# A change to a kernel

A Trainium2 kernel in raw Bass. Each change is traced through the code before it is run; then its result is given, and at the end why.

## The inputs

From the reference program:

~~~python
D_MODEL = 1024
BATCH = 1
SEQ = 512
DEPTH = 1
N_META = 16
CHUNK = 128
PAD_FRONT = CHUNK - N_META
D_MIX = D_MODEL
RET_HEADS = 4
RET_DK = D_MIX // 2 // RET_HEADS
RET_DV = D_MIX // 2 // RET_HEADS
MLSTM_HEADS = 4
MLSTM_DH = D_MIX // 2 // MLSTM_HEADS
CONV_K = 5
N_EXPERTS = 16
EC_CAPACITY = 2
D_FF = 128 * ((8 * D_MODEL // 3 + 127) // 128)
ROPE_BASE = 10000.0
EPS = 1e-6
NEG = -1e30
RET_QK = RET_HEADS * RET_DK
RET_V = RET_HEADS * RET_DV
ML_W = MLSTM_HEADS * MLSTM_DH
N_GATES = 4 * MLSTM_HEADS
PROJ_SIZES = (RET_QK, RET_QK, RET_V, RET_V, ML_W, ML_W, ML_W, ML_W, N_GATES)
PROJ_COLS = sum(PROJ_SIZES)
SPLIT_AT = tuple(int(s) for s in np.cumsum(PROJ_SIZES)[:-1])
N_MEM = 256
SSD_D_INNER = D_MODEL
SSD_HEAD_DIM = 64
SSD_HEADS = SSD_D_INNER // SSD_HEAD_DIM
SSD_GROUPS = 4
SSD_HEADS_PER_GROUP = SSD_HEADS // SSD_GROUPS
SSD_STATE = 128
SSD_CONV = 4
SSD_CHUNK = 128
SSD_CONV_DIM = SSD_D_INNER + 2 * SSD_GROUPS * SSD_STATE
DIL_HEADS_PER_GROUP = 4
def setup_inputs(seed=0):
    out = dict(first_inputs(seed))
    for name, value in second_inputs(seed + 1).items():
        if name != "x":
            out[name + "_2"] = value
    return out
def setup_inputs(seed=0):
    import zlib
    import numpy as np
    out = dict(_drawn_inputs(seed))
    spreads = {}
    factors = {'conv_b': 3.337,
     'dil_q_norm_w_2': 6.268,
     'dil_k_norm_w_2': 6.015,
     'mem_norm_w_2': 5.351,
     'mem_q_norm_w_2': 7.268,
     'mem_k_norm_w_2': 5.875,
     'ssd_conv_b_2': 8.0,
     'ssd_d_2': 8.0,
     'ssd_norm_w_2': 5.457,
     'norm_ffn_w_2': 3.942}
    for name, (base, spread) in spreads.items():
        noise = np.random.default_rng([zlib.crc32(name.encode()), seed]).standard_normal(out[name].shape)
        drawn = base * np.exp(spread * noise) if base else spread * noise
        out[name] = jnp.asarray(drawn.astype(out[name].dtype))
    for name, factor in factors.items():
        out[name] = (out[name] * factor).astype(out[name].dtype)
    return out
~~~

## The kernel

This version passes the check below. Parts that the changes do not touch are left out, as marked.

~~~python
from contextlib import ExitStack, contextmanager
import concourse.bass as bass
from concourse import mybir
ALU = mybir.AluOpType
ACT = mybir.ActivationFunctionType
F32 = mybir.dt.float32
I32 = mybir.dt.int32
U32 = mybir.dt.uint32
F32R = mybir.dt.float32r
AX_X = mybir.AxisListType.X
P = 128
D = 1024
KD = D // P
SEQ = 512
# ... lines 15 to 17 left out
EPS = 1e-6
NEG = -1e30
NT = SEQ // P
X_TILES = [(i, P, META + P * i) for i in range(NT)]
META_TILE = (NT, META, 0)
ALL_TILES = X_TILES + [META_TILE]
BY_POSITION = [META_TILE] + X_TILES
HEADS = 4
# ... lines 26 to 41 left out
class Stage:
# ... lines 43 to 49 left out
    def sb(self, name, shape, dt=F32, side="left"):
        return self.stack.enter_context(self.nc.sbuf_tensor(f"{self.name}_{name}", shape, dt, side=side,
                                                            align_bytes=MATMUL_ALIGN if dt == F32R else 32))
    def ps(self, name, shape, dt=F32):
        return self.stack.enter_context(self.nc.psum_tensor(f"{self.name}_{name}", shape, dt))
    def sem(self, name):
        return self.nc.alloc_semaphore(f"{self.name}_{name}")
# ... lines 57 to 61 left out
    before = nc.snapshot_sems()
    yield
    free_semaphores(nc, before)
class InOrder:
    def __init__(self, eng, sem):
        self.eng, self.sem, self.n = eng, sem, 0
    def issue(self, ins):
        self.n += 1
        ins.then_inc(self.sem, 1)
    def settle(self):
        self.eng.wait_ge(self.sem, self.n)
    def __call__(self, ins):
        self.issue(ins)
        self.settle()
def load(nc, name, pairs):
    with Stage(nc, name) as st:
        landed = st.sem("landed")
        with nc.Block() as block:
            @block.sync
            def _(sp):
                for dst, src in pairs:
                    sp.dma_start(dst, src).then_inc(landed, 16)
                sp.wait_ge(landed, 16 * len(pairs))
def normalise(nc, name, x, tiles, gain_col, ident, xT, gain_row=None, kept=None, feed=None, prime=False, loads=(), late_loads=(),
              ahead=None, tile_product=None, gain_in=None, tile_loads=None, side_loads=()):
# ... lines 87 to 89 left out
        ssq = st.sb("ssq", [P, n_tiles])
# ... lines 91 to 93 left out
        scaled = st.sb("scaled", [P, 2, D]) if kept is None else None
        gained = st.sb("gained", [P, 2, KD, P]) if split and kept is None else None
        turned = st.ps("turned", [P, 2, D])
        x_in = [st.sem(f"x_in{n}") for n in range(n_tiles if tile_loads else 0)]
        gain_done, high_done = st.sem("gain_done"), st.sem("high_done")
        cleared, squared, inverted, rooted = (st.sem(s) for s in ("cleared", "squared", "inverted", "rooted"))
        scale_done, turn_done, evac_done = st.sem("scale_done"), st.sem("turn_done"), st.sem("evac_done")
        dve_order, loaded, late_in, side_in = (st.sem(s) for s in ("dve_order", "loaded", "late_in", "side_in"))
        def turned_of(n):
            return turned[:, n % 2, :].rearrange("p (k c) -> p k c", k=KD)[:, :, 0:tiles[n][1]]
# ... lines 104 to 182 left out
                def apply_gain(n):
                    rows = tiles[n][1]
                    if n == 0 and side_loads:
                        dve.wait_ge(side_in, 16 * len(side_loads))
                    dve.wait_ge(turn_done, n + 1)
                    if n >= 2 and split:
                        dve.wait_ge(evac_done, n - 1)
                    gain = gain_col.unsqueeze(2).broadcast_to([P, KD, rows])
                    dve.tensor_tensor(to_split(n), turned_of(n), gain, ALU.mult).then_inc(gain_done, 1)
# ... lines 192 to 215 left out
                def _(pool):
                    feed.pool(pool)
# ... lines 218 to 268 left out
        self.col, self.rows, self.parts, self.tokens, self.after = col, rows, parts, tokens, after
# ... lines 270 to 273 left out
def added_chunks(w, source, x, tiles):
    return [(w[:, :, n * 256:(n + 1) * 256], source, token_jobs(
        tiles, 256, lambda nc, i, r, ps, n=n: nc.vector.tensor_tensor(
# ... lines 277 to 284 left out
def project(nc, name, chunks, wide=256, k_max=KD):
# ... lines 286 to 290 left out
    for _, job in jobs:
# ... lines 292 to 295 left out
        high = st.sb("high", [P, 2, k_max, wide], F32R)
        low = st.sb("low", [P, 2, k_max, wide], F32R)
# ... lines 298 to 312 left out
            def _(sp):
                for c, (w, _, _) in enumerate(chunks):
                    if c >= 2:
                        sp.wait_ge(low_done, c - 1)
                    sp.dma_start(slot_of(raw, c), w).then_inc(raw_in[c % 2], 16)
# ... lines 318 to 358 left out
            def _(act):
                def split(c):
                    act.wait_ge(raw_in[c % 2], 16 * (c // 2 + 1))
                    act.copy(slot_of(high, c), slot_of(raw, c)).then_inc(high_done, 1)
                split_and_take_out(act, "act", split)
            @block.vector
            def _(dve):
                def split(c):
                    dve.wait_ge(high_done, c + 1)
                    dve.tensor_tensor(slot_of(low, c), slot_of(raw, c), slot_of(high, c).bitcast(F32),
                                      ALU.subtract).then_inc(low_done, 1)
                split_and_take_out(dve, "dve", split)
SIDES = 3
class Feed:
    def __init__(self, nc, st, name, chunks, banks=3, wide=256, k_max=KD, pause=(), lead=0, side=(NT, 256),
                 dve_first=False, ring=None, primed=False, offset=0, kept=None):
        self.nc, self.chunks, self.banks, self.dve_first = nc, chunks, banks, dve_first
        self.jobs = [(c, job) for c, (_, _, js, *_) in enumerate(chunks) for job in js]
        self.first, self.last = {}, {}
        for n, (c, _) in enumerate(self.jobs):
# ... lines 379 to 382 left out
        for n, (_, job) in enumerate(self.jobs):
# ... lines 384 to 388 left out
        self.lag = banks - 1
# ... lines 390 to 392 left out
        self.n_chunks, self.ticks = len(chunks), self.when[-1] + banks + 3
        self.begin = self.end = 0
        self.at = {"pe": 0, "act": 0, "dve": 0, "pool": 0, "sp": 0}
# ... lines 396 to 402 left out
        self.raw, self.high, self.low = ring
# ... lines 404 to 428 left out
    def allot(self, ticks):
        assert all(a == self.end for a in self.at.values()), self.at
        self.begin, self.end = self.end, min(self.end + ticks, self.ticks)
    def allot_to(self, tick):
        self.allot(max(0, tick + self.lead - self.end))
    def run_to(self, tick, extra=None, first=None):
        self.run(max(0, tick + self.lead - self.end), extra, first=first)
# ... lines 436 to 438 left out
        self.at[engine] = max(self.at[engine], stop)
# ... lines 440 to 445 left out
        kp, nk, cols = self.chunks[c][0].shape
# ... lines 447 to 460 left out
    def sp(self, sp, r=0, rounds=1):
# ... lines 462 to 556 left out
    def dve(self, dve, r=0, rounds=1):
        for t in self.share("dve", r, rounds):
            self.take_out(dve, "dve", self.job_at.get(t - self.lag))
            self.follow(dve, "dve", t)
# ... lines 561 to 565 left out
    def pool(self, pool, r=0, rounds=1):
        for t in self.share("pool", r, rounds):
            for c in range(1 if self.primed else 0, self.splits()):
                if t == self.split_tick(c) and not (c == 0 and self.dve_first):
                    owner, at = self.chunk(c)
                    pool.wait_ge(owner.high_done, at + 1)
                    pool.tensor_tensor(owner.slot_of(owner.low, at), owner.slot_of(owner.raw, at),
                                       owner.slot_of(owner.high, at).bitcast(F32), ALU.subtract
                                       ).then_inc(owner.low_done, 1)
    def wait_for(self, engine, n):
        eng, count = self.place[n]
        engine.wait_ge(self.taken[eng], count)
    def run(self, ticks=None, extra=None, last=None, first=None):
# ... lines 579 to 581 left out
            def _(sp):
                if extra is not None:
                    extra(sp)
                self.sp(sp)
                if last is not None:
                    last(sp)
            @block.scalar
            def _(act):
                self.act(act)
            @block.vector
            def _(dve):
                if first is not None:
                    first(dve)
                self.dve(dve)
            @block.gpsimd
            def _(pool):
                self.pool(pool)
            @block.tensor
            def _(pe):
                self.pe(pe)
    def load(self, name, pairs, ticks, before=None):
        landed = self.nc.alloc_semaphore(name + "_landed")
# ... lines 604 to 611 left out
def split_of(st, name, shape, side="left"):
# ... lines 613 to 618 left out
            def _(act):
                for src, (high, _) in pairs:
                    act.copy(high, src).then_inc(high_done, 1)
            @block.vector
            def _(dve):
                for n, (src, (high, low)) in enumerate(pairs):
                    dve.wait_ge(high_done, n + 1)
                    dve.tensor_tensor(low, src, high.bitcast(F32), ALU.subtract).then_inc(low_done, 1)
                dve.wait_ge(low_done, len(pairs))
# ... lines 628 to 630 left out
    for n, (i, rows, _) in enumerate(tiles):
        order.issue(dve.bn_stats(stats[:rows, h * n_t + n, :], y[:rows, i, part]))
    order.settle()
    for n, (i, rows, _) in enumerate(tiles):
# ... lines 635 to 641 left out
    for n, (i, rows, _) in enumerate(tiles):
# ... lines 643 to 651 left out
    scale = float(P) ** -0.5
# ... lines 653 to 673 left out
        landed, trig_in, rot_half, rotated, abs_done, soft_done, arg_done = (
            st.sem(s) for s in ("landed", "trig_in", "rot_half", "rotated", "abs_done", "soft_done", "arg_done"))
        exp_done, decay_ready, scored, weighted_ready, mix_done, mix_out = (
            st.sem(s) for s in ("exp_done", "decay_ready", "scored", "weighted_ready", "mix_done", "mix_out"))
        var_ready, root_ready, dve_order, act_order = (
            st.sem(s) for s in ("var_ready", "root_ready", "dve_order", "act_order"))
# ... lines 680 to 694 left out
            def _(pool):
                feed.pool(pool)
# ... lines 697 to 829 left out
        turned = st.ps("turned", [P, len(ALL_TILES), 16])
        moved, abs_done, soft_done, rows_done, turn_done, copied, stored, dve_order, act_order = (
            st.sem(s) for s in ("moved", "abs_done", "soft_done", "rows_done", "turn_done", "copied", "stored",
                                "dve_order", "act_order"))
# ... lines 834 to 879 left out
            def _(pool):
                feed.pool(pool)
# ... lines 882 to 893 left out
            def _(sp):
                for g in range(4):
                    sp.dma_start(gates[:, g, :], gates16[g * HEADS:(g + 1) * HEADS, :]).then_inc(moved, 16)
                feed.sp(sp, 0, 2)
                sp.wait_ge(rows_done, 1)
                sp.dma_start(scratch, top[:, :, :]).then_inc(stored, 16)
                feed.sp(sp, 1, 2)
                sp.wait_ge(stored, 16)
def clear(nc, name, aps, value=0.0):
    with Stage(nc, name) as st:
        done = st.sem("done")
        with nc.Block() as block:
            @block.vector
            def _(dve):
                for ap in aps:
                    dve.memset(ap, value).then_inc(done, 1)
                dve.wait_ge(done, len(aps))
def mlstm(nc, io, qk, v1, mo, y, g_col, exp_col, max_dram, feed, mo_last):
    scale = float(P) ** -0.5
# ... lines 913 to 931 left out
        landed, scored, raw_ready, arg_ready, exp_ready, weight_ready, mix_done, mix_out = (
            st.sem(s) for s in ("landed", "scored", "raw_ready", "arg_ready", "exp_ready", "weight_ready",
                                "mix_done", "mix_out"))
        var_ready, root_ready, gn_in, dve_order = (
            st.sem(s) for s in ("var_ready", "root_ready", "gn_in", "dve_order"))
# ... lines 937 to 964 left out
            def _(pool):
                feed.pool(pool)
# ... lines 967 to 1118 left out
def turn_rows(nc, name, x, tiles, ident, xT, k_tiles=KD, feed=None):
    split = isinstance(xT, tuple)
    with Stage(nc, name) as st:
        turned = st.ps("turned", [P, 2, D])
        turn_done, high_done, taken = st.sem("turn_done"), st.sem("high_done"), st.sem("taken")
        def turned_of(n):
            return turned[:, n % 2, 0:k_tiles * P].rearrange("p (k c) -> p k c", k=k_tiles)[:, :, 0:tiles[n][1]]
# ... lines 1126 to 1141 left out
            def _(act):
                for n in range(len(tiles)):
                    if split:
                        act.wait_ge(turn_done, n + 1)
                        act.copy(part(xT[0], n), turned_of(n)).then_inc(high_done, 1)
                    if feed is not None:
                        feed.act(act, n, len(tiles))
# ... lines 1149 to 1162 left out
                def _(pool):
                    feed.pool(pool)
                @block.sync
                def _(sp):
                    feed.sp(sp)
# ... lines 1168 to 1179 left out
        turned = st.ps("turned", [P, 1024])
        taken = st.sem("taken")
        u_stored, h_stored, logits_done, shifted, exp_done, aff_done, turn_done, idx_done, slot_turned = (
            st.sem(s) for s in ("u_stored", "h_stored", "logits_done", "shifted", "exp_done", "aff_done",
                                "turn_done", "idx_done", "slot_turned"))
        dve_order = st.sem("dve_order")
# ... lines 1186 to 1198 left out
            def _(pool):
                for q in range(FF_AHEAD):
                    for half in range(2):
                        pool.wait_ge(ring.high_done, 2 * q + half + 1)
                        ring.make_low(pool, q, half).then_inc(ring.low_done, 1)
# ... lines 1204 to 1253 left out
            def _(act):
                act.wait_ge(shifted, 1)
                act.activation(logits[:, :, :], logits[:, :, :], ACT.Exp).then_inc(exp_done, 1)
                for q in range(FF_RING):
                    act.wait_ge(ring.raw_in[q], 16)
                    for half in range(2):
                        act.copy(ring.half_of(ring.high, q, half), ring.half_of(ring.raw, q, half)
                                 ).then_inc(ring.high_done, 1)
# ... lines 1262 to 1264 left out
FF_BLOCKS = [b for c in range(FF_N) for b in [("gate", c), ("up", c)] + ([("down", c - 2)] if c >= 2 else [])]
# ... lines 1266 to 1277 left out
        self.high = st.sb("expert_high", [P, FF_RING, KD * FF_CHUNK], F32R)
        self.raw_in = [st.sem(f"expert_raw_in{s}") for s in range(FF_RING)]
        self.low = [st.sb(f"expert_low{q}", [P, KD * FF_CHUNK], F32R) for q in range(FF_AHEAD)]
# ... lines 1281 to 1297 left out
    def load(self, sp, e, q):
        kind, c = FF_BLOCKS[q]
        first, width = FF_CHUNKS[c]
        src = self.tensors[kind][bass.ds(e, 1)].squeeze(0)[:, KD * first:KD * (first + width)]
        sp.dma_start(self.slot_of(self.raw, q)[:, 0:KD * width], src).then_inc(self.raw_in[q % FF_RING], 16)
# ... lines 1303 to 1312 left out
    at = {b: q for q, b in enumerate(FF_BLOCKS)}
    block_of, half_of, raw, high, low, raw_in, high_done, low_done = (
        ring.block_of, ring.half_of, ring.raw, ring.high, ring.low, ring.raw_in, ring.high_done, ring.low_done)
# ... lines 1316 to 1336 left out
        silu_done, hidden_done, turn_done, t_high_done, t_low_done, result_out, y_added, result_free = (
            st.sem(s) for s in ("silu_done", "hidden_done", "turn_done", "t_high_done", "t_low_done",
                                "result_out", "y_added", "result_free"))
# ... lines 1340 to 1364 left out
            def _(sp):
                def loads(e, first):
                    for q in range(first, FF_NB):
                        sp.wait_ge(low_done, (e * FF_NB + q) * 2 + 2)
                        ring.load(sp, e, q)
                loads(0, FF_RING + FF_AHEAD)
                with sp.Fori(1, EXPERTS) as e:
                    loads(e, 0)
# ... lines 1373 to 1428 left out
                    def turn(c):
                        s, width = c % 2, FF_CHUNKS[c][1]
                        slot = turn_slot(c)
                        pe.wait_ge(hidden_done, e * FF_N + c + 3)
                        pe.wait_ge(t_low_done, e * FF_N + c + (2 if c in (0, FF_N - 1) else 1))
                        for t in range(width // P):
                            last = pe.transpose(turn_p[:, slot, t * CAP:(t + 1) * CAP],
                                                hidden[:, s, t * P:(t + 1) * P], ident[:CAP, :CAP])
                        last.then_inc(turn_done, 1)
# ... lines 1438 to 1557 left out
def first_block(nc, io, h, h_dram, ident, dbg=None):
# ... lines 1559 to 1563 left out
    with Stage(nc, "b1") as st:
        cols = st.sb("cols", [P, COLS_1_N])
        h_pairs = [(h[:, 0:NT, :], io["x"][0].rearrange("(i p) d -> p i d", p=P)),
                   (h[0:META, NT, :], io["meta_tokens"])]
        def gain(name):
            a, n = COLS_1[name]
            return cols[:, a:a + n]
        gains = Stage(nc, "gains")
        gain_in = gains.sem("gain_in")
        with Stage(nc, "mix") as mx:
            normed = Stage(nc, "normed1")
# ... lines 1575 to 1721 left out
N_MEM = 256
# ... lines 1723 to 1726 left out
SSD_CONV = 4
XBC = D + 2 * SSD_GROUPS * P
XBC_TILES = XBC // P
DIL = ((128, 1), (512, 4), (2048, 16))
DIL_J = 4
DIL_HD = 64
DIL_HEADS = len(DIL) * DIL_J
DIL_W = DIL_HEADS * DIL_HD
MEM_HD = 192
MEM_W = HEADS * MEM_HD
# ... lines 1737 to 1744 left out
PEER_HEADS = 8
# ... lines 1746 to 1748 left out
SEQ_TILES = [(i, P, P * i) for i in range(NT)]
# ... lines 1750 to 1754 left out
def rms_groups(nc, name, xs, groups, width, gain, feed=None):
    n = len(xs)
    with Stage(nc, name) as st:
        squares = st.sb("squares", [P, 2, groups * width])
        ssq = st.sb("ssq", [P, n, groups])
        squared, summed, inverted, rooted, dve_order = (
            st.sem(s) for s in ("squared", "summed", "inverted", "rooted", "dve_order"))
        def grouped(ap):
            return ap.rearrange("p (g w) -> p g w", g=groups)
        with nc.Block() as block:
            @block.scalar
            def _(act):
                for i in range(n):
                    if i >= 2:
                        act.wait_ge(summed, i - 1)
                    act.activation(squares[:, i % 2, :], xs[i], ACT.Square).then_inc(squared, 1)
                if feed is not None:
                    feed.act(act, 0, 3)
                act.wait_ge(inverted, 1)
                act.activation(ssq[:, :, :], ssq[:, :, :], ACT.Sqrt).then_inc(rooted, 1)
# ... lines 1775 to 1777 left out
            def _(dve):
                order = InOrder(dve, dve_order)
                for i in range(n):
                    dve.wait_ge(squared, i + 1)
                    dve.tensor_reduce(ssq[:, i, :], grouped(squares[:, i % 2, :]), AX_X, ALU.add
                                      ).then_inc(summed, 1)
                dve.wait_ge(summed, n)
                order(dve.tensor_scalar(ssq[:, :, :], ssq[:, :, :], 1.0 / width, EPS, ALU.mult, ALU.add))
                dve.reciprocal(ssq[:, :, :], ssq[:, :, :]).then_inc(inverted, 1)
                if feed is not None:
                    feed.dve(dve, 0, 3)
                dve.wait_ge(rooted, 1)
                for i in range(n):
                    x = grouped(xs[i])
                    order(dve.tensor_tensor(x, x, ssq[:, i, :].unsqueeze(2).broadcast_to([P, groups, width]),
                                            ALU.mult))
                    own = gain[i] if isinstance(gain, list) else gain
                    g = (own.unsqueeze(1).broadcast_to([P, groups, width]) if own.shape[1] == width
                         else grouped(own))
                    order(dve.tensor_tensor(x, x, g, ALU.mult))
                if feed is not None:
                    feed.dve(dve, 2, 3)
            if feed is not None:
                @block.tensor
                def _(pe):
                    feed.pe(pe)
                @block.gpsimd
                def _(pool):
                    feed.pool(pool)
# ... lines 1807 to 1812 stand in the diff
        soft = st.sb("soft", [SSD_HEADS, SEQ])
        acum = st.sb("acum", [SSD_HEADS, SEQ])
        ones = st.sb("ones", [SSD_HEADS, SEQ])
        a = st.sb("a", [SSD_HEADS, 1])
        dt_col = st.sb("dt_col", [P, NT, SSD_HEADS])
        small = st.ps("small", [P, NT, 2, SSD_HEADS])
        turned = st.ps("turned", [P, 2, D])
        abs_done, soft_done, a_done, rows_done, cols_turned, x_turned, x_out, stored, dve_order, act_order = (
            st.sem(s) for s in ("abs_done", "soft_done", "a_done", "rows_done", "cols_turned", "x_turned", "x_out",
                                "stored", "dve_order", "act_order"))
        bias, a_log = COLS_2["dt_bias"][0], COLS_2["a_log"][0]
        with nc.Block() as block:
            @block.vector
            def _(dve):
                order = InOrder(dve, dve_order)
                order(dve.memset(ones[:, :], 1.0))
                order(dve.tensor_scalar(dt_raw[:, :], dt_raw[:, :], cols[:SSD_HEADS, bias:bias + 1], None, ALU.add))
# ... lines 1830 to 1832 left out
                order(dve.scalar_tensor_tensor(dt[:, :], dt_raw[:, :], 0.0, soft[:, :], ALU.max, ALU.add))
# ... lines 1834 to 1851 left out
            def _(act):
                order = InOrder(act, act_order)
                act.activation(a[:, :], cols[:SSD_HEADS, a_log:a_log + 1], ACT.Exp).then_inc(a_done, 1)
                act.wait_ge(abs_done, 1)
                order(act.activation(soft[:, :], soft[:, :], ACT.Exp, scale=-1.0))
                act.activation(soft[:, :], soft[:, :], ACT.Ln, bias=1.0).then_inc(soft_done, 1)
                feed.act(act)
            @block.gpsimd
            def _(pool):
                feed.pool(pool)
# ... lines 1862 to 1884 left out
            def _(sp):
                feed.sp(sp, 0, 2)
                sp.wait_ge(rows_done, 1)
                sp.dma_start(scratch, acum[:, :]).then_inc(stored, 16)
                feed.sp(sp, 1, 2)
                sp.wait_ge(stored, 16)
def ssd(nc, io, xbc, acum_dram, acum_col, x_dt, z, y, feed, z_end):
    ring = 2 * SSD_RATIO
    with Stage(nc, "ssd") as st:
# ... lines 1894 to 1900 left out
        landed, scored, raw_ready, arg_ready, exp_ready, weight_ready, mix_done, mix_out, dve_order = (
            st.sem(s) for s in ("landed", "scored", "raw_ready", "arg_ready", "exp_ready", "weight_ready",
                                "mix_done", "mix_out", "dve_order"))
        rows_in = [st.sem("rows_in0"), st.sem("rows_in1")]
        with nc.Block() as block:
            @block.sync
            def _(sp):
# ... lines 1908 to 1914 left out
                sp.dma_start(keep[:, :, :], io["c_keep"]).then_inc(landed, 16)
                sp.dma_start(skip[:, :], io["ssd_d_row"].partition_broadcast(P)).then_inc(landed, 16)
# ... lines 1917 to 1921 left out
                sp.wait_ge(landed, 32)
            @block.gpsimd
            def _(pool):
                feed.pool(pool)
            @block.scalar
            def _(act):
                for p in range(SSD_HEADS):
                    g = p // SSD_RATIO
                    if p % SSD_RATIO == 0:
                        if p:
                            act.wait_ge(weight_ready, NT * p)
                        for n in range(NT):
                            act.wait_ge(scored, g * NT + n + 1)
                            act.copy(raw[:, n, n * P:], scores[:, (g * NT + n) % 2, n * P:]).then_inc(raw_ready, 1)
# ... lines 1936 to 1942 left out
            def _(dve):
                order = InOrder(dve, dve_order)
                dve.wait_ge(landed, 32)
                def exponents(p, n):
# ... lines 1947 to 1952 left out
                    dve.tensor_scalar(arg[:, m % 3, n * P:], xbc[:, p % ring, n * P:], acum_col[:, n, p:p + 1], 0.0,
                                      ALU.subtract, ALU.min).then_inc(arg_ready, 1)
# ... lines 1955 to 1961 left out
                def take_out(p):
                    part = slice(p * SSD_HD, (p + 1) * SSD_HD)
                    dve.wait_ge(mix_done, NT * (p + 1))
                    dve.scalar_tensor_tensor(y[:, :, part], y[:, :, part], skip[:, p:p + 1],
                                             mixed[:, p % 2, 0:NT * SSD_HD].rearrange("p (i e) -> p i e", i=NT),
                                             ALU.mult, ALU.add).then_inc(mix_out, 1)
# ... lines 1968 to 2012 left out
def rope(nc, io, qk, feed):
# ... lines 2014 to 2017 left out
    with Stage(nc, "rope") as st:
# ... lines 2019 to 2025 left out
        landed, reduced, sines, dve_order = (st.sem(s) for s in ("landed", "reduced", "sines", "dve_order"))
        with nc.Block() as block:
            @block.sync
            def _(sp):
                sp.dma_start(pos_i[:, :], io["positions"]).then_inc(landed, 16)
                sp.dma_start(inv[:, :], io["c_inv"].partition_broadcast(P)).then_inc(landed, 16)
                feed.sp(sp)
                sp.wait_ge(landed, 32)
# ... lines 2034 to 2065 left out
            def _(act):
                feed.act(act, 0, 4)
                act.wait_ge(reduced, 1)
                act.activation(rest[:, :, :, :], rest[:, :, :, :], ACT.Sin).then_inc(sines, 1)
                feed.act(act, 3, 4)
            @block.gpsimd
            def _(pool):
                feed.pool(pool)
            @block.tensor
            def _(pe):
                feed.pe(pe)
def attend(nc, name, units, ident, groups, wide, scale, s, pT, feed):
    n_u = len(units)
    rounds = n_u + 2
    with Stage(nc, name) as st:
# ... lines 2081 to 2083 left out
        turned = st.ps("turned", [P, 2, 512])
        mixed = st.ps("mixed", [P, 512])
        scored, masked, peaked, exped, turn_done, turn_out, mix_done, mix_out, dve_order = (
            st.sem(x) for x in ("scored", "masked", "peaked", "exped", "turn_done", "turn_out", "mix_done",
                                "mix_out", "dve_order"))
        with nc.Block() as block:
            @block.tensor
            def _(pe):
# ... lines 2092 to 2099 left out
                def turn(u):
# ... lines 2101 to 2174 left out
            def _(pool):
                feed.pool(pool)
            @block.sync
            def _(sp):
                feed.sp(sp)
# ... lines 2180 to 2206 left out
        dve_order = InOrder(nc.vector, st.sem("best_order"))
# ... lines 2208 to 2230 left out
        feed = Feed(nc, st, "proj_query", [(w_q[:, :, n * 256:(n + 1) * 256], hnT, [job(2 * n), job(2 * n + 1)])
                                           for n in range(PEER_HEADS)], banks=2, lead=1, dve_first=True)
# ... lines 2233 to 2238 left out
DENSE = NT - 1
# ... lines 2240 to 2250 left out
LATE = 2
ROW_RING = 7
# ... lines 2253 to 2402 left out
def peer_experts(nc, io, hn, hnT, h, ident, found, late, table, a_dram, g_dram, h_dram, out):
# ... lines 2404 to 2414 left out
    with Stage(nc, "peer") as st:
# ... lines 2416 to 2479 left out
        with nc.Block() as block:
# ... lines 2481 to 2571 left out
                def turn(i):
                    pe.wait_ge(select.finished, i + 2)
                    if i >= 1:
                        pe.wait_ge(turn_taken, i)
                    for w, src in enumerate((select.picked[:, 0, :, :].rearrange("p h t -> p (h t)"),
                                             select.picked[:, 1, :, :].rearrange("p h t -> p (h t)"),
                                             select.gates[:, (i + 1) % 2, :])):
                        pe.transpose(ps[:, 6, w * P:(w + 1) * P], src, ident[:, :]).then_inc(turn_done, 1)
# ... lines 2580 to 2705 left out
            def _(dve):
                accumulated = 0
                for q in range(PEER_BLOCKS):
# ... lines 2709 to 2724 left out
                    for task in plan[q]:
# ... lines 2726 to 2742 left out
                        elif kind == "dot":
# ... lines 2744 to 2746 left out
                            dve.scalar_tensor_tensor(row, row, 1.0, hn[:, DENSE, :], ALU.mult, ALU.mult,
                                                     accum_out=dots[:, n:n + 1]).then_inc(row_used, 1)
# ... lines 2749 to 2765 left out
def final_norms(nc, io, h_dram, x, others, ident, uT, feed):
    with Stage(nc, "fin") as st:
        gains = st.sb("gains", [P, 2, D])
        squares = st.sb("squares", [P, 2, D])
        scaled = st.sb("scaled", [P, 2, D])
        ssq = st.sb("ssq", [P, 2, NT])
        rstd = st.sb("rstd", [P, 2, NT])
        turned = st.ps("turned", [P, 2, D])
        x_in = [st.sem(f"x_in{i}") for i in range(NT)]
        gain_in = [st.sem(f"gain_in{w}") for w in range(2)]
        others_in, cleared, dve_order = (st.sem(s) for s in ("others_in", "cleared", "dve_order"))
        squared, inverted, rooted, scale_done = ([st.sem(f"{s}{w}") for w in range(2)] for s in (
            "squared", "inverted", "rooted", "scale_done"))
        turn_done, high_done, low_done = (st.sem(s) for s in ("turn_done", "high_done", "low_done"))
        def part(buf, i):
            return buf[:, :, i * P:(i + 1) * P]
        def turned_of(i):
            return turned[:, i % 2, :].rearrange("p (k c) -> p k c", k=KD)
        with nc.Block() as block:
# ... lines 2785 to 2818 left out
            def _(dve):
                order = InOrder(dve, dve_order)
                dve.memset(ssq[:, :, :], 1.0).then_inc(cleared, 1)
                for s in range(NT + 2):
                    for w, i in ((0, s), (1, s - 1)):
                        if 0 <= i < NT:
                            one = ssq[:, w, i:i + 1]
# ... lines 2826 to 2844 left out
            def _(pool):
                feed.pool(pool)
# ... lines 2847 to 2857 left out
def second_block(nc, io, x, h_dram, ident, out, dbg=None):
# ... lines 2859 to 2864 left out
    x_dram = nc.dram_tensor("scratch_x", [P, NT, D], F32).ap()
    qkv_dram = nc.dram_tensor("scratch_qkv", [NT, P, 3 * DIL_W], F32).ap()
    with Stage(nc, "b2") as st:
        cols = st.sb("cols", [P, COLS_2_N])
        def gain(name):
            a, n = COLS_2[name]
            return cols[:, a:a + n]
        with Stage(nc, "branches") as br:
            normed = Stage(nc, "normed")
# ... lines 2874 to 2896 left out
            def split_merged(t):
                def take_high(nc):
                    nc.scalar.copy(source["merged"][0][:, t, :], merged[:, t, :]).then_inc(merged_high, 1)
# ... lines 2900 to 2918 left out
            def added(n, i, rows, col):
                cols = slice(n * 256, (n + 1) * 256)
                def emit(nc, ps):
                    nc.vector.wait_ge(x_back, 16)
# ... lines 2923 to 2929 left out
            mem_tiles = [(i, P, P * i) for i in range(N_MEM // P)]
            w_kv = io["w_mem_kv_2"][0].rearrange("(k p) c -> p k c", p=P)
            w_o = io["w_out_2"][0].rearrange("(k p) c -> p k c", p=P)
            dil_end = KD
            mkv_end = dil_end + 2 * (2 * MEM_W // 256)
# ... lines 2935 to 2944 left out
            with Stage(nc, "ssdbuf") as s1:
# ... lines 2946 to 2951 left out
                conv_done, silu_done, x_stored = s1.sem("conv_done"), s1.sem("silu_done"), s1.sem("x_stored")
                w0, b0 = COLS_2["conv_w"][0], COLS_2["conv_b"][0]
                def convolved(t):
                    def emit(nc, ps):
# ... lines 2956 to 2958 left out
                        done = SSD_CONV * t
                        for back in range(SSD_CONV):
# ... lines 2961 to 2965 left out
                            else:
                                nc.vector.wait_ge(conv_done, done + back - t)
# ... lines 2968 to 2992 left out
                def store_x(sp):
                    sp.dma_start(x_dram, x[:, 0:NT, :]).then_inc(x_stored, 16)
# ... lines 2995 to 3010 left out
                y_ssd = y
            mq = br.sb("mq", [P, NT, MEM_W])
            dilS = split_of(br, "dilS", [P, dil_k, SEQ])
            with Stage(nc, "dilbuf") as s1:
                qkv = s1.sb("qkv", [P, NT, 3 * DIL_W])
                y = x[:, NT, :].rearrange("p (i c) -> p i c", i=NT)
                q_gain = s1.sb("q_gain", [P, DIL_HD])
                k_gain = s1.sb("k_gain", [P, DIL_HD])
# ... lines 3019 to 3049 left out
                spare = [qkv[:, r, 0:2 * DIL_W].rearrange("p (g w) -> p g w", g=len(DIL)) for r in range(NT)]
                feed.allot(20)
                attend(nc, "dil", units, ident, len(DIL), SEQ, float(DIL_HD) ** -0.5, spare[0:2], spare[2:4], feed)
                feed.run()
                if dbg: dbg("y_dil", y[:, :, :])
                turn_rows(nc, "turn_dil", y, SEQ_TILES, ident, dilS, dil_k)
            free_semaphores(nc, branch_sems)
            normed.stack.close()
            with own_semaphores(nc), Stage(nc, "merge") as s1:
                ssd_side = Stage(nc, "ssdside")
                ssdS = split_of(ssd_side, "ssdS", [P, KD, SEQ], side="right")
                mkv = s1.sb("mkv", [P, N_MEM // P, 2 * MEM_W])
                merged = s1.sb("merged", [P, KD, SEQ])
                q_gain = s1.sb("q_gain", [P, MEM_HD])
                k_gain = s1.sb("k_gain", [P, MEM_HD])
                gated, merged_high, merged_low = (s1.sem(s) for s in ("gated", "merged_high", "merged_low"))
                x_back = s1.sem("x_back")
                mem_side = Stage(nc, "memside")
                mem = mem_side.sb("mem", [P, N_MEM // P, D], side="right")
# ... lines 3069 to 3095 stand in the diff
                        b = min(end, (a // P + 1) * P)
                        yield a // P, a % P, b - a
                        a = b
                y = mq
                units = [([[(mqT[a:a + n, t, i * P:(i + 1) * P], mkT[a:a + n, t, :]) for t, a, n in pieces_of(hd)]],
                          N_MEM, None,
                          (lambda g, n, hd=hd: mkv[:, n, MEM_W + hd * MEM_HD:MEM_W + (hd + 1) * MEM_HD]),
                          y[:, i, hd * MEM_HD:(hd + 1) * MEM_HD]) for i in range(NT) for hd in range(HEADS)]
                spare = [mkv[:, r % 2, r // 2 * N_MEM:(r // 2 + 1) * N_MEM].unsqueeze(1) for r in range(4)]
                feed.allot_to(ssd_end)
                attend(nc, "mem", units, ident, 1, N_MEM, float(MEM_HD) ** -0.5, spare[0:2], spare[2:4], feed)
                if dbg: dbg("y_mem", y[:, :, :])
                turn_rows(nc, "turn_mem", y, SEQ_TILES, ident, memS, mem_k)
                ssd_side.stack.close()
                out_side = Stage(nc, "outside")
                source["merged"] = split_of(out_side, "outS", [P, KD, SEQ], side="right")
# ... lines 3112 to 3114 left out
        with Stage(nc, "peerbuf") as s1:
            hn = s1.sb("hn", [P, NT, D])
# ... lines 3117 to 3198 left out
def kernel(**inputs):
# ... lines 3200 to 3209 left out
    done = run_bass_kernel_spmd(nc, [arrays], core_ids=[0])
    return done.results[0]["result"]
~~~

## The check

Each version is built for the chip and then run in the instruction-level simulator with its race detector on. The run must end, and the outputs must be finite and agree with the reference within bounds. A version can fail by a data race, a semaphore race, a deadlock, NaN or inf, wrong values, a read of memory that it has not written, or a refusal by the build. The simulator fills memory that was never written with NaN and refuses most reads of bytes that still belong to an earlier tile.

## Change 1, to the kernel above

~~~diff
--- before.py
+++ after.py
@@ -1807,6 +1807,216 @@
                 @block.sync
                 def _(sp):
                     feed.sp(sp)
+def memory_path(nc, feed, ticks, ident, mem, mem_gain, mem_uT, mkv, mq, y_ssd, ssdS, mqT, mkT, q_gain, k_gain, loads, x_reload):
+    n_mem = N_MEM // P
+    first_mem, first_q, first_k = NT, NT + n_mem, 2 * NT + n_mem
+    wide = MEM_W // P
+    flat = mkv[:, :, :].rearrange("p a b -> p (a b)")
+    scaled = [flat[:, i * D:(i + 1) * D] for i in range(n_mem)]
+    gained = [flat[:, 2 * D:3 * D].rearrange("p (k c) -> p k c", k=KD),
+              flat[:, 0:D].rearrange("p (k c) -> p k c", k=KD)]
+    spare = [flat[:, 2 * D:3 * D], flat[:, D:2 * D]]
+    with Stage(nc, "mpath") as st:
+        mem_ssq = st.sb("mem_ssq", [P, n_mem])
+        mem_inv = st.sb("mem_inv", [P, n_mem])
+        mem_rstd = st.sb("mem_rstd", [P, n_mem])
+        q_ssq = st.sb("q_ssq", [P, NT, HEADS])
+        k_ssq = st.sb("k_ssq", [P, n_mem, HEADS])
+        turned = st.ps("turned", [P, 2, D])
+        mem_in, row_in = st.sem("mem_in"), st.sem("row_in")
+        turn_done, slot_free, ssd_high = st.sem("turn_done"), st.sem("slot_free"), st.sem("ssd_high")
+        cleared, mem_squared, mem_inverted, mem_rooted, mem_scaled, mem_high, mem_low = (
+            st.sem("mem_" + x) for x in ("cleared", "squared", "inverted", "rooted", "scaled", "high", "low"))
+        q_squared, q_summed, q_inverted, q_rooted, q_normed = (
+            st.sem("q_" + x) for x in ("squared", "summed", "inverted", "rooted", "normed"))
+        k_squared, k_summed, k_inverted, k_rooted, k_normed = (
+            st.sem("k_" + x) for x in ("squared", "summed", "inverted", "rooted", "normed"))
+        dve_order = st.sem("dve_order")
+        def turned_of(m, k_tiles):
+            return turned[:, m % 2, 0:k_tiles * P].rearrange("p (k c) -> p k c", k=k_tiles)
+        def grouped(ap):
+            return ap.rearrange("p (g w) -> p g w", g=HEADS)
+        def cols(i):
+            return slice(i * P, (i + 1) * P)
+        with nc.Block() as block:
+            @block.sync
+            def _(sp):
+                for dst, at in loads[:1]:
+                    sp.dma_start(dst, at).then_inc(mem_in, 16)
+                for dst, at in loads[1:]:
+                    sp.dma_start(dst, at).then_inc(row_in, 16)
+                for t in range(7):
+                    feed.sp(sp, t, ticks)
+                sp.wait_ge(turn_done, NT)
+                dst, at, landed = x_reload
+                sp.dma_start(dst, at).then_inc(landed, 16)
+                feed.sp(sp, ticks - 1, ticks)
+            @block.gpsimd
+            def _(pool):
+                feed.pool(pool)
+            @block.tensor
+            def _(pe):
+                def turn(m, x, k_tiles):
+                    if m >= 2:
+                        pe.wait_ge(slot_free, m - 1)
+                    for k in range(k_tiles):
+                        last = pe.transpose(turned[:, m % 2, k * P:(k + 1) * P], x[:, k * P:(k + 1) * P], ident[:, :])
+                    last.then_inc(turn_done, 1)
+                feed.pe(pe, 0, ticks)
+                turn(0, y_ssd[:, 0, :], KD)
+                turn(1, y_ssd[:, 1, :], KD)
+                feed.pe(pe, 1, ticks)
+                turn(2, y_ssd[:, 2, :], KD)
+                turn(3, y_ssd[:, 3, :], KD)
+                feed.pe(pe, 2, ticks)
+                pe.wait_ge(mem_scaled, 1)
+                turn(first_mem, scaled[0], KD)
+                feed.pe(pe, 3, ticks)
+                pe.wait_ge(mem_scaled, 2)
+                turn(first_mem + 1, scaled[1], KD)
+                for t in range(4, 8):
+                    feed.pe(pe, t, ticks)
+                pe.wait_ge(mem_low, n_mem)
+                feed.pe(pe, 8, ticks)
+                for i in range(NT):
+                    pe.wait_ge(q_normed, i + 1)
+                    turn(first_q + i, mq[:, i, :], wide)
+                    feed.pe(pe, 9 + i, ticks)
+                for t in range(9 + NT, 18):
+                    feed.pe(pe, t, ticks)
+                for i in range(n_mem):
+                    pe.wait_ge(k_normed, i + 1)
+                    turn(first_k + i, mkv[:, i, 0:MEM_W], wide)
+                    feed.pe(pe, 18 + i, ticks)
+                feed.pe(pe, ticks - 1, ticks)
+            @block.scalar
+            def _(act):
+                def ssd_rows(i):
+                    act.wait_ge(turn_done, i + 1)
+                    act.copy(ssdS[0][:, :, cols(i)], turned_of(i, KD)).then_inc(ssd_high, 1)
+                def mem_scale(i):
+                    act.wait_ge(mem_inverted, i + 1)
+                    act.activation(mem_rstd[:, i:i + 1], mem_inv[:, i:i + 1], ACT.Sqrt).then_inc(mem_rooted, 1)
+                    act.wait_ge(mem_rooted, i + 1)
+                    act.wait_ge(mem_squared, n_mem)
+                    act.activation(scaled[i], mem[:, i, :], ACT.Copy, scale=mem_rstd[:, i:i + 1]
+                                   ).then_inc(mem_scaled, 1)
+                def mem_rows(i):
+                    act.wait_ge(slot_free, first_mem + i + 1)
+                    act.copy(mem_uT[0][:, :, cols(i)], gained[i]).then_inc(mem_high, 1)
+                feed.act(act, 0, ticks)
+                ssd_rows(0)
+                ssd_rows(1)
+                feed.act(act, 1, ticks)
+                ssd_rows(2)
+                ssd_rows(3)
+                feed.act(act, 2, ticks)
+                act.wait_ge(mem_in, 16)
+                act.wait_ge(cleared, 1)
+                for i in range(n_mem):
+                    act.activation(spare[i], mem[:, i, :], ACT.Square, accum_out=mem_ssq[:, i:i + 1]
+                                   ).then_inc(mem_squared, 1)
+                mem_scale(0)
+                mem_scale(1)
+                feed.act(act, 3, ticks)
+                mem_rows(0)
+                mem_rows(1)
+                feed.act(act, 4, ticks)
+                act.wait_ge(mem_scaled, n_mem)
+                for i in range(NT):
+                    if i >= 2:
+                        act.wait_ge(q_summed, i - 1)
+                    act.activation(mem[:, i % 2, 0:MEM_W], mq[:, i, :], ACT.Square).then_inc(q_squared, 1)
+                feed.act(act, 5, ticks)
+                act.wait_ge(q_inverted, 1)
+                act.activation(q_ssq[:, :, :], q_ssq[:, :, :], ACT.Sqrt).then_inc(q_rooted, 1)
+                for t in range(6, 16):
+                    feed.act(act, t, ticks)
+                act.wait_ge(q_summed, NT)
+                for i in range(n_mem):
+                    act.activation(mem[:, i, 0:MEM_W], mkv[:, i, 0:MEM_W], ACT.Square).then_inc(k_squared, 1)
+                act.wait_ge(k_inverted, 1)
+                act.activation(k_ssq[:, :, :], k_ssq[:, :, :], ACT.Sqrt).then_inc(k_rooted, 1)
+                for t in range(16, ticks):
+                    feed.act(act, t, ticks)
+            @block.vector
+            def _(dve):
+                order = InOrder(dve, dve_order)
+                def ssd_rows(i):
+                    dve.wait_ge(ssd_high, i + 1)
+                    dve.tensor_tensor(ssdS[1][:, :, cols(i)], turned_of(i, KD), ssdS[0][:, :, cols(i)].bitcast(F32),
+                                      ALU.subtract).then_inc(slot_free, 1)
+                def mem_invert(i):
+                    one = mem_ssq[:, i:i + 1]
+                    dve.wait_ge(mem_squared, i + 1)
+                    order(dve.tensor_scalar(one, one, 1.0 / D, EPS, ALU.mult, ALU.add))
+                    dve.reciprocal(mem_inv[:, i:i + 1], one).then_inc(mem_inverted, 1)
+                def apply_gain(i):
+                    dve.wait_ge(turn_done, first_mem + i + 1)
+                    dve.tensor_tensor(gained[i], turned_of(first_mem + i, KD),
+                                      mem_gain.unsqueeze(2).broadcast_to([P, KD, P]), ALU.mult).then_inc(slot_free, 1)
+                def mem_rows(i):
+                    dve.wait_ge(mem_high, i + 1)
+                    dve.tensor_tensor(mem_uT[1][:, :, cols(i)], gained[i], mem_uT[0][:, :, cols(i)].bitcast(F32),
+                                      ALU.subtract).then_inc(mem_low, 1)
+                def summed(ssq, squared, done, n):
+                    for i in range(n):
+                        dve.wait_ge(squared, i + 1)
+                        dve.tensor_reduce(ssq[:, i, :], grouped(mem[:, i % 2, 0:MEM_W]), AX_X, ALU.add
+                                          ).then_inc(done, 1)
+                def inverted(ssq, summed_sem, n, done):
+                    dve.wait_ge(summed_sem, n)
+                    order(dve.tensor_scalar(ssq[:, :, :], ssq[:, :, :], 1.0 / MEM_HD, EPS, ALU.mult, ALU.add))
+                    dve.reciprocal(ssq[:, :, :], ssq[:, :, :]).then_inc(done, 1)
+                def norm(x, root, gain, done):
+                    x = grouped(x)
+                    order(dve.tensor_tensor(x, x, root.unsqueeze(2).broadcast_to([P, HEADS, MEM_HD]), ALU.mult))
+                    dve.tensor_tensor(x, x, gain.unsqueeze(1).broadcast_to([P, HEADS, MEM_HD]), ALU.mult
+                                      ).then_inc(done, 1)
+                def take_turned(m, out):
+                    dve.wait_ge(turn_done, m + 1)
+                    dve.tensor_copy(out, turned_of(m, wide)).then_inc(slot_free, 1)
+                dve.memset(mem_ssq[:, :], 1.0).then_inc(cleared, 1)
+                feed.dve(dve, 0, ticks)
+                ssd_rows(0)
+                ssd_rows(1)
+                feed.dve(dve, 1, ticks)
+                ssd_rows(2)
+                ssd_rows(3)
+                feed.dve(dve, 2, ticks)
+                mem_invert(0)
+                mem_invert(1)
+                apply_gain(0)
+                feed.dve(dve, 3, ticks)
+                apply_gain(1)
+                mem_rows(0)
+                mem_rows(1)
+                feed.dve(dve, 4, ticks)
+                summed(q_ssq, q_squared, q_summed, NT)
+                feed.dve(dve, 5, ticks)
+                inverted(q_ssq, q_summed, NT, q_inverted)
+                dve.wait_ge(q_rooted, 1)
+                dve.wait_ge(row_in, 32)
+                for i in range(NT):
+                    norm(mq[:, i, :], q_ssq[:, i, :], q_gain, q_normed)
+                    feed.dve(dve, 6 + i, ticks)
+                for i in range(NT):
+                    take_turned(first_q + i, mqT[:, :, cols(i)])
+                    feed.dve(dve, 10 + i, ticks)
+                for t in range(10 + NT, 16):
+                    feed.dve(dve, t, ticks)
+                summed(k_ssq, k_squared, k_summed, n_mem)
+                inverted(k_ssq, k_summed, n_mem, k_inverted)
+                feed.dve(dve, 16, ticks)
+                dve.wait_ge(k_rooted, 1)
+                for i in range(n_mem):
+                    norm(mkv[:, i, 0:MEM_W], k_ssq[:, i, :], k_gain, k_normed)
+                feed.dve(dve, 17, ticks)
+                for i in range(n_mem):
+                    take_turned(first_k + i, mkT[:, :, cols(i)])
+                    feed.dve(dve, 18 + i, ticks)
+                for t in range(18 + n_mem, ticks):
+                    feed.dve(dve, t, ticks)
 def ssd_prepare(nc, io, cols, dt_raw, xbc, ident, acum_col, xs, x_dt, scratch, x_stored, feed):
     with Stage(nc, "ssp") as st:
         dt = st.sb("dt", [SSD_HEADS, SEQ])
@@ -3069,27 +3279,17 @@
                 mem_uT = split_of(mem_side, "mem_uT", [P, KD, N_MEM], side="right")
                 feed = merge_feed
                 feed.attach(s1)
-                feed.load("load_mem", [(mem[:, :, :], io["mem_2"][0].rearrange("(i p) d -> p i d", p=P)),
-                                       (q_gain[:, :], io["mem_q_row"].partition_broadcast(P)),
-                                       (k_gain[:, :], io["mem_k_row"].partition_broadcast(P))], 3)
-                feed.allot_to(dil_end)
-                normalise(nc, "norm_mem", mem, mem_tiles, gain("mem_g"), ident, mem_uT, feed=feed)
-                feed.allot(4)
-                turn_rows(nc, "turn_ssd", y_ssd, SEQ_TILES, ident, ssdS, feed=feed)
-                feed.allot(6)
-                rms_groups(nc, "norm_mq", [mq[:, i, :] for i in range(NT)], HEADS, MEM_HD, q_gain[:, :], feed)
                 mqT = s1.sb("mqT", [P, MEM_W // P, SEQ])
-                feed.allot(2)
-                turn_rows(nc, "turn_mq", mq, SEQ_TILES, ident, mqT, MEM_W // P, feed)
-                feed.run_to(mkv_end + feed.lag, lambda sp: sp.dma_start(x[:, 0:NT, :], x_dram).then_inc(x_back, 16))
+                mkT = s1.sb("mkT", [P, MEM_W // P, N_MEM])
+                feed.allot(22)
+                memory_path(nc, feed, 22, ident, mem, gain("mem_g"), mem_uT, mkv, mq, y_ssd, ssdS, mqT, mkT,
+                            q_gain[:, :], k_gain[:, :],
+                            [(mem[:, :, :], io["mem_2"][0].rearrange("(i p) d -> p i d", p=P)),
+                             (q_gain[:, :], io["mem_q_row"].partition_broadcast(P)),
+                             (k_gain[:, :], io["mem_k_row"].partition_broadcast(P))],
+                            (x[:, 0:NT, :], x_dram, x_back))
                 mem_side.stack.close()
-                feed.allot(2)
-                rms_groups(nc, "norm_mk", [mkv[:, i, 0:MEM_W] for i in range(N_MEM // P)], HEADS, MEM_HD,
-                           k_gain[:, :], feed)
-                mkT = s1.sb("mkT", [P, MEM_W // P, N_MEM])
                 memS = source["mem"] = split_of(s1, "memS", [P, mem_k, SEQ])
-                feed.allot(1)
-                turn_rows(nc, "turn_mk", mkv, mem_tiles, ident, mkT, MEM_W // P, feed)
                 def pieces_of(hd):
                     a, end = hd * MEM_HD, (hd + 1) * MEM_HD
                     while a < end:
~~~

### Trace

1. Hunks in order.
 - Hunk 1 adds `memory_path`, one Block over 22 feed ticks. Its buffers are PSUM `turned` [P, 2, D], five small SBUF tiles, views of `mkv` (`flat`, `scaled`, `gained`, `spare`), `mem` reused for squares, `mq`, `ssdS`, `mem_uT`, `mqT` and `mkT`. It adds its own semaphores.
 - Hunk 2 removes `feed.load`, `normalise`, two `rms_groups`, three `turn_rows` calls and the `run_to` that reloaded `x`. It moves `mkT` earlier, allots 22 ticks and calls `memory_path`.

2. Shapes. MEM_W = 4*192 = 768 and `mkv` is [P, 2, 1536], so `flat` has 3072 = 3*D columns. `scaled` is [0:1024] and [1024:2048]. `gained` is [2048:3072] and [0:1024]. `spare` is [2048:3072] and [1024:2048]. All lie in bounds. `wide` = 6, so `mqT` [P, 6, 512] and `mkT` [P, 6, 256] match `take_turned`. The turns are m = 0..3 (ssd), 4..5 (mem), 6..9 (q) and 10..11 (k).

3. Does the two-slot `turned` ring hold? `pe.wait_ge(slot_free, m - 1)` makes turn 2 wait for 1, turn 6 for 5 and turn 11 for 10. `slot_free` rises on DVE in turn order: four `ssd_rows`, two `apply_gain`, four q copies, two k copies. The ACT read in `ssd_rows` precedes the DVE one through `ssd_high`. The ring closes. Each slot is D*4 = 4 KiB, two whole banks, so the slots share no bank.

4. Do the aliases in `flat` collide? ACT writes its squares into `spare`, and `act.wait_ge(mem_squared, n_mem)` precedes both scaled writes, which covers `scaled[1]` over `spare[1]`. `gained[0]` overwrites `spare[0]` after DVE has waited on `mem_squared`. `gained[1]` overwrites `scaled[0]` after `turn_done` 6, and the skill page on TensorE says matmuls complete in program order, so turn 4 has been read. ACT reads `gained[i]` after `slot_free` 5 and 6; DVE reads it again after `mem_high`. Closed.

5. Are the statistics ordered? `memset(mem_ssq)` raises `cleared`, and ACT waits for it. `order(...)` settles before the reciprocal, and ACT waits on its own `mem_rooted` before using `mem_rstd` as a scale. For q, `q_summed` 4, `q_inverted` and `q_rooted` form a chain. `mem` becomes the q square buffer only after `mem_scaled` 2; trip i = 2 waits `q_summed` 1 and trip 3 waits 2. The two gain rows are awaited together by `row_in` 32. Closed.

6. Does the x reload overwrite a live `y_ssd`? Should `y_ssd` lie in `x`, whose buffer line is left out, `sp.wait_ge(turn_done, NT)` means all four ssd transposes have read it. `added` waits `x_back` 16, which `x_reload` still increments once. Closed.

7. Can the feed deadlock? Earlier calls such as `feed.dve(dve, 0, 3)` followed by `feed.dve(dve, 2, 3)` imply that a later round catches up, so the SP jump from 6 to 21 and the PE jump from 19 to 21 lose no ticks.
 - PE before tick 3 needs `mem_scaled` 1, which ACT and DVE reach after their tick 2.
 - PE at turn 8 needs `slot_free` 7. DVE makes it after ticks 6..9, which need no PE work past tick 9, and PE has already run 10.
 - PE before tick 18 needs `k_normed` 1, made after DVE tick 16, and PE has run through 17.
 No cycle appears among printed waits.

8. Is space a danger? At the old memory norm, `scaled` and `gained` would take 8 KiB each if allocated. Now `mqT` 12 KiB plus `mkT` 6 KiB stand beside `mem_side`. The total cannot be formed.

9. The K half of `mkv` has a different producer. The feed projects it: dil_end = 8 and mkv_end = 8 + 2*6 = 20. If `w_kv` is taken in column order, K is three chunks of two jobs, 8..13. With a lag of 2 and no lead, their take-outs fall on ticks 10..15. PE starts them after `pe.wait_ge(mem_low, n_mem)`, so the reuse of `flat` by these writes is ordered behind the reads of `gained`.

10. Now the reader. After `for t in range(6, 16): feed.act(act, t, ticks)` ACT runs `act.wait_ge(q_summed, NT)` and then `act.activation(mem[:, i, 0:MEM_W], mkv[:, i, 0:MEM_W], ACT.Square)`. What orders this read after the take-outs into `mkv`? `q_summed` reached 4 around DVE tick 4, long before job 8. It protects the square buffer in `mem` and says nothing of `mkv`.

11. Could DVE's take-outs be ordered some other way? `feed.dve` calls `self.take_out(dve, "dve", self.job_at.get(t - self.lag))`, and `place` records per job an engine and a count in `taken`. `wait_for` is the method that turns this into a wait, and `memory_path` never calls it. DVE may be at tick 12 when ACT has finished tick 15 as far as the printed waits go. With three banks, PE job 13 waits at most for the bank of job 10, so even an ACT wait on job 13 would leave jobs 11 and 12 unordered.

12. Could ACT be the sole taker, so that queue order suffices? The Trainium skill's VectorE page reports stale same-engine read-after-write without a semaphore, and includes a ScalarE accumulator output used as the next op's scale. This code settles such pairs itself, as in `act.wait_ge(mem_rooted, i + 1)`. Thus an ACT take-out also needs ordering, such as a wait on `taken`. The body of `take_out` is left out, but no settle appears in the printed code.

13. What did the removed code supply? `feed.run_to(mkv_end + feed.lag, ...)` ran a whole Block to its end before `rms_groups(nc, "norm_mk", ...)` opened another. The Block boundary stood between the writes to `mkv` and the square. The merge into a single Block removes that boundary and puts only `q_summed` in its place.

14. The remaining k accesses are ordered behind the faulty one: DVE reduces after `k_squared`, normalises after `k_rooted`, and PE turns after `k_normed`. DVE's own earlier K take-outs are not settled before `norm` either, since the chain through ACT's square does not include them.

15. Weighing: the ring, the aliases, the reload and the tick order close. The open access is ACT's square of `mkv[:, i, 0:MEM_W]`, which nothing orders after the feed's writes. The region already holds written bytes from `scaled` and `gained`, so stale data would be finite rather than NaN. The race detector needs only the missing order. The forecast is a data race on `mkv`, with the reservation that `take_out` is unseen.

Verdict before the run: it fails with a data race (chance of passing: 12 in 100).

### Result

The version failed with a data race.

~~~text
RaceCondition: Single-core race (core 0)
READ(merge_mkv) without proper synchronization with prior op WRITE(merge_mkv) which is Activation instruction #1423, but this READ is only synchronized with Activation instructions through #1420.
Prior Instruction I-14013 : ACT TensorCopy wait:S[branches_proj_br_product_done]>=13 out=[dt.float32@merge_mkv_set+512:[[3072, 128], [1, 256]]] in=[dt.float32@merge_proj_br_out_set:[[1536, 128], [1, 256]]]  update:S[branches_proj_br_taken_by_act]++1
Current Instruction I-14020 : ACT Activation wait:S[mpath_q_summed]>=4 out=[dt.float32@memside_mem_set:[[2048, 128], [1, 768]]] in=[dt.float32@merge_mkv_set:[[3072, 128], [1, 768]], 0, 1, 0] func=ActivationFunctionType.Square  update:S[mpath_k_squared]++1
~~~

## Trying a fix

Step 10 found this fault. ACT writes job 12 in I-14013 (`product_done` 13, `merge_mkv` + 512); the square I-14020 waits only for `mpath_q_summed` 4. ACT is to await K jobs 8 to 13 on `taken`, which through `k_squared` also covers DVE.

~~~diff
--- before.py
+++ after.py
@@ -1934,4 +1934,6 @@
                     feed.act(act, t, ticks)
                 act.wait_ge(q_summed, NT)
+                for n in range(KD, KD + n_mem * MEM_W // 256):
+                    feed.wait_for(act, n)
                 for i in range(n_mem):
                     act.activation(mem[:, i, 0:MEM_W], mkv[:, i, 0:MEM_W], ACT.Square).then_inc(k_squared, 1)
~~~

The loop covers jobs 8 to 13, all six K take-outs, before the first square; DVE's reduce and norm follow through `k_squared` and `k_rooted`. With lag 2 and likely no lead, job 13 is taken at tick 15, which both engines issue before this point, so no cycle is expected. The risks are a left-out `place` entry that counts otherwise, a lead that makes the wait a deadlock, or a later hidden race. Passing is likely. Chance of passing: 84 in 100.

The patched version passed the check.

The run confirms that waiting for the K take-outs before ACT's square closes the reported race, without the deadlock that the forecast feared; the patched version was not run on a chip. It cures the fault. Which `taken` counter counts each K job rests on the left-out `place`. Given up is an overlap: the square at i = 0 also awaits tile 1's three jobs.

## Why change 1 failed

The rule that decides the case comes from the message, and the code obeys it elsewhere: queue order on ACT is not completion, so a read of an earlier ACT write needs a wait that covers that write or a later ACT compute instruction, an explicit drain of ACT, or a Block boundary between the two. The message counts in this way: the read is synchronized "through #1420", and the write is #1423. Before the change the `run_to` Block ended before the `norm_mk` Block began.

Chip harm is unclear: the Trainium skill's VectorE page measured stale same-engine reads, one with a ScalarE accumulator, but also that an intervening DVE op removes them. This ACT pair, with instructions possibly between, was not run.

The trace in hindsight. Steps 10 and 12 decided it, and step 9's job numbering fits the message.

Step 11's "even an ACT wait on job 13 would leave jobs 11 and 12 unordered" argues from PE's bank waits, which bear on a wait for job 13's product. A wait on job 13's take-out count would also cover each earlier take-out of the same engine. Its DVE example is also not the reported pair.

Step 14's second fault, DVE take-outs unsettled before `norm`, is false on step 9's ticks. DVE issues its reduces of `summed(k_ssq, ...)` after tick 15, and `inverted` waits for them by `dve.wait_ge(summed_sem, n)` before `norm`. A wait that counts a later DVE compute instruction also covers the take-outs issued before it. The message shows that ACT takes job 12; which engine takes each other K job is left out. Step 6 rested on the unseen buffer of `y_ssd`, and step 9 on the unseen chunk order.

To carry over. When separate Blocks are merged into one, list each read that the old Block boundary ordered after a feed's take-outs, and check that a wait covering the take-out or a later compute instruction of the writing engine, or an explicit drain of that engine that the reader knows of, replaces it, even where writer and reader share an engine.
